# A change to a kernel

A Trainium2 kernel in Tile. Each change is traced through the code before it is run; then its result is given, and at the end why.

## The inputs

From the reference program:

~~~python
D_MODEL = 2048
BATCH = 1
SEQ = 256
DEPTH = 1
MEM_LEN = 256
D_FF = 256 * math.ceil(8 * D_MODEL / 3 / 256)
BRANCH_WIDTH = D_MODEL // 2
N_BRANCH = 3
CONV_WIDTH = BRANCH_WIDTH
CONV_K = 3
NSA_HEAD_DIM = 64
NSA_HEADS = BRANCH_WIDTH // NSA_HEAD_DIM
NSA_GROUPS = 4
NSA_HPG = NSA_HEADS // NSA_GROUPS
NSA_KV = NSA_GROUPS * NSA_HEAD_DIM
CMP_LEN = 32
CMP_STRIDE = 16
CMP_HIDDEN = 4 * NSA_HEAD_DIM
SLC_LEN = 64
SLC_TOP = 16
WIN = 512
Q_BLOCK = 128
MEM_HEADS = 4
MEM_HEAD_DIM = BRANCH_WIDTH // MEM_HEADS
EPS = 1e-6
NEG_INF = -1e30
FORCE_SCORE = 1e9
IN_SPLITS = (CONV_WIDTH, CONV_WIDTH, CONV_WIDTH,
             NSA_HEADS * NSA_HEAD_DIM,
             6 * NSA_KV,
             3 * NSA_HEADS,
             MEM_HEADS * MEM_HEAD_DIM,
             N_BRANCH * D_MODEL)
D_IN = sum(IN_SPLITS)
kernel_name = 'hybrid_conv_nsa_mem_macaron'
~~~

The reference program's inputs, by name, type and shape:

~~~text
x: float32 [1, 256, 2048]
mem: float32 [1, 256, 2048]
ffn1_norm: float32 [1, 2048]
ffn1_w_gate: float32 [1, 2048, 5632]
ffn1_w_up: float32 [1, 2048, 5632]
ffn1_w_down: float32 [1, 5632, 2048]
mix_norm: float32 [1, 2048]
mem_norm: float32 [1, 2048]
w_in: float32 [1, 2048, 12848]
conv_w: float32 [1, 3, 1024]
nsa_q_norm: float32 [1, 64]
nsa_kc_norm: float32 [1, 64]
nsa_ks_norm: float32 [1, 64]
nsa_kw_norm: float32 [1, 64]
cmp_pe_k: float32 [1, 32, 64]
cmp_w1_k: float32 [1, 2048, 256]
cmp_w2_k: float32 [1, 256, 64]
cmp_pe_v: float32 [1, 32, 64]
cmp_w1_v: float32 [1, 2048, 256]
cmp_w2_v: float32 [1, 256, 64]
w_mem_kv: float32 [1, 2048, 2048]
mem_q_norm: float32 [1, 256]
mem_k_norm: float32 [1, 256]
w_branch: float32 [1, 3, 1024, 2048]
w_o: float32 [1, 2048, 2048]
ffn2_norm: float32 [1, 2048]
ffn2_w_gate: float32 [1, 2048, 5632]
ffn2_w_up: float32 [1, 2048, 5632]
ffn2_w_down: float32 [1, 5632, 2048]
~~~

## The kernel

This version passes the check below. Parts that the changes do not touch are left out, as marked.

~~~python
from collections import deque
from contextlib import ExitStack
import numpy as np
import concourse.bass as bass
import concourse.tile as tile
# ... lines 6 to 11 stand in the diff
AX = mybir.AxisListType
P = 128
S = 256
KT = 16
D_MODEL = 2048
HID = 44
NQ = 4
HPQ = HID // NQ
CH = 8
EPS = 1e-6
# ... lines 22 to 24 left out
def order(group, late):
    out = []
    if late == "k":
        n = len(group[0])
        out = [(j, kts[i], i == 0, i == n - 1) for i in range(n) for j, kts in enumerate(group)]
    elif late:
        for j, kts in enumerate(group):
            out += [(j, k, i == 0, False) for i, k in enumerate(kts[:len(kts) - late])]
        for j, kts in enumerate(group):
            rest = kts[len(kts) - late:]
            out += [(j, k, False, i == late - 1) for i, k in enumerate(rest)]
    else:
        for j, kts in enumerate(group):
            out += [(j, k, i == 0, i == len(kts) - 1) for i, k in enumerate(kts)]
    return out
ALLK = list(range(KT))
def plan_mem():
    gs = [([("kv", f, ALLK) for f in range(4)], "k")]
    return gs + [([("kv", 2 * p, ALLK), ("kv", 2 * p + 1, ALLK)], 0) for p in range(2, 8)]
def plan_ffn():
    gs = []
    for q in range(NQ):
        for f in range(q * HPQ, (q + 1) * HPQ):
            gs.append(([("gate", f, ALLK), ("up", f, ALLK)], 2 if f == 0 else 0))
        ks = list(range(q * HPQ, (q + 1) * HPQ))
        for p in range(8):
            gs.append(([("down", 2 * p, ks), ("down", 2 * p + 1, ks)], 1 if p == 0 else 0))
    return gs
def plan_mix():
    gs = []
    for p in range(4):
        gs.append(([("qm", 2 * p, ALLK), ("qm", 2 * p + 1, ALLK)], 2 if p == 0 else 0))
    for i in range(0, 8, 2):
        gs.append(([("c", i, ALLK), ("u", i, ALLK)], 0))
        gs.append(([("c", i + 1, ALLK), ("u", i + 1, ALLK)], 0))
        gs.append(([("b", i, ALLK), ("b", i + 1, ALLK)], 0))
    for n in (0, 2, 4, None, 1, 3, 5):
        gs.append(([("ng", 0, ALLK)] if n is None else [("nkv", 2 * n, ALLK), ("nkv", 2 * n + 1, ALLK)], 0))
    for p in range(4):
        gs.append(([("nq", 2 * p, ALLK), ("nq", 2 * p + 1, ALLK)], 0))
    for br in (0, 2, 1):
        for d in range(KT):
            gs.append(([("gm%d" % br, d, ALLK), ("wb%d" % br, d, list(range(8)))], 0))
# ... lines 68 to 73 stand in the diff
NFIRST = 64
# ... lines 75 to 101 stand in the diff
        nc.scalar.activation(self.wh[:, :w], raw[:, :w], AF.Copy)
        nc.vector.tensor_tensor(self.wl[:, :w], raw[:, :w], self.wh[:, :w].bitcast(F32), op=ALU.subtract)
class Trunk:
    def __init__(self, ctx, tc, a):
        self.tc, self.nc, self.a = tc, tc.nc, a
        pool = lambda name, **k: ctx.enter_context(tc.tile_pool(name=name, **k))
        self.cp = pool("cp", bufs=1)
        self.xs = pool("xs", bufs=16)
        self.hp = pool("hp", bufs=16)
        self.wp = pool("wp", bufs=4)
        self.tp = pool("tp", bufs=2)
        self.sm = pool("sm", bufs=2)
        PS = bass.MemoryType.PSUM
        self.psw = pool("psw", bufs=2, space=PS)
        self.psa = pool("psa", bufs=1, space=PS)
        self.gains = self.cp.tile([P, NFIRST], F32, name="gains")
# ... lines 118 to 123 stand in the diff
        v = self.nc.vector
# ... lines 125 to 132 stand in the diff
        if lo >= NFIRST:
            src, lo, hi = self.par, lo - NFIRST, hi - NFIRST
        return src[:, lo:hi] if i is None else src[:, lo + i:lo + i + n]
    @property
    def ident(self):
        return self.p("ident")
    def spawn(self, gen):
        if self.step(gen):
            self.active.append(gen)
    @staticmethod
    def step(gen):
        return next(gen, StopIteration) is not StopIteration
    def tick(self):
        self.active = [g for g in self.active if self.step(g)]
        if self.queue:
            self.spawn(self.queue.popleft())
# ... lines 149 to 157 stand in the diff
            if before:
# ... lines 159 to 172 stand in the diff
        nc.vector.tensor_tensor(t[:, part], ps[:, part, :S], t[:, part], op=ALU.add)
        return t
    def split(self, src, pool=None, tag="h", scale=None):
        nc = self.nc
        h = (pool or self.hp).tile([P, 2, S], F32R, name=tag, tag=tag)
        if scale is None:
            nc.scalar.activation(h[:, 0, :], src, AF.Copy)
            nc.vector.tensor_tensor(h[:, 1, :], src, h[:, 0, :].bitcast(F32), op=ALU.subtract)
        else:
            nc.scalar.activation(h[:, 0, :], src, AF.Copy, scale=scale)
# ... lines 183 to 212 stand in the diff
            yield
            ps = self.psa.tile([P, 512], F32, name="prb", tag="pt", bufs=2)
            for tt in range(2):
                nc.tensor.transpose(ps[:, tt * P:(tt + 1) * P], r[:, tt:tt + 1].to_broadcast([P, P]), self.ident)
            nc.vector.tensor_copy(rb, ps[:, :S])
        return r, rb, side()
    def both(self, rb):
        return rb.unsqueeze(1).to_broadcast([P, 2, S])
    def head_scale(self, ps, out, r, width, post):
        nc = self.nc
        n = out.shape[2]
        rr = self.sm.tile([P, 2, 2], F32, name="rr", tag="rr")
        nc.vector.scalar_tensor_tensor(rr[:, 0, :], r, 1.0 / width, r, op0=ALU.mult, op1=ALU.mult)
        nc.vector.tensor_scalar(rr[:, 1, :], r, post, None, op0=ALU.mult)
        t = self.sm.tile([P, 2, n], F32, name="hs", tag="hs%d" % n)
# ... lines 228 to 245 stand in the diff
        ps = self.psa.tile([P, 512], F32, name="pstat", tag="pt", bufs=2)
        for tt in range(2):
            for j in range(2):
                c = 4 * tt + 2 * j
                nc.tensor.matmul(ps[:, c:c + 2], sq[:, j, tt * P:(tt + 1) * P], self.p("half"), start=True, stop=True)
        return ps[:, 0:8].rearrange("p (t o) -> p t o", t=2)
    def to_tokens(self, t, out):
        nc = self.nc
        ps = self.psa.tile([P, 512], F32, name="ptok", tag="pt", bufs=2)
        for tt in range(2):
            for j in range(2):
                c = (2 * tt + j) * P
                nc.tensor.transpose(ps[:, c:c + P], t[:, j, tt * P:(tt + 1) * P], self.ident)
        nc.scalar.activation(out, ps.rearrange("p (t j f) -> p t j f", t=2, j=2), AF.Copy)
    def ffn(self, stream, Xs, rb, xp, finish, ticks=0, tail=None):
        nc = self.nc
        plan = iter(plan_ffn())
        for q in range(NQ):
            H = {}
            for f in range(q * HPQ, (q + 1) * HPQ):
                t = self.evac(self.proj(stream, *next(plan), [Xs, Xs], ticks if f == 0 else 0))
                nc.vector.tensor_tensor(t, t, self.both(rb), op=ALU.mult)
                s = self.tp.tile([P, S], F32, name="s", tag="s", bufs=3)
                nc.scalar.activation(s, t[:, 0, :], AF.Silu)
# ... lines 270 to 292 stand in the diff
            nc.tensor.transpose(pb[:, tt * P:(tt + 1) * P], ck[:, tt, :].to_broadcast([P, P]), self.ident)
        for j in range(2):
            nc.vector.scalar_tensor_tensor(k[:, j, :], t[:, j, :], self.gg[:, 3 + j:4 + j], pb[:, :S],
                                           op0=ALU.mult, op1=ALU.mult)
    def values(self, t, rb, v):
        self.nc.vector.tensor_tensor(t, t, self.both(rb), op=ALU.mult)
        yield
# ... lines 300 to 322 stand in the diff
            if h == 2:
                for n in range(2):
                    self.spawn(self.mem_key(ts[n], n, r, km[n]))
            t = self.evac(ps)
            self.spawn(self.mem_key(t, h, r, km[h]) if h < 4 else self.values(t, rb, vm[h - 4]))
            if h < 6:
                for pr in (2 * h - 4, 2 * h - 3):
                    x = x1.tile([P, 2, S], F32, name="x1_%d" % pr)
                    nc.sync.dma_start(x, a["xT"][:, 2 * pr:2 * pr + 2, :])
                    if pr == 0:
                        self.norm_begin()
                    xp.append(x)
                    Xs += self.norm_pair(x, pr, "g1", self.xs, "xs")
            if h == 6:
                r1, rb1, side = self.norm_end()
# ... lines 338 to 346 stand in the diff
        for qt in range(2):
            for j in range(2):
                nc.tensor.matmul(ps[:, qt, :], qm[h][:, j, qt * P:(qt + 1) * P], km[h][:, j, :],
                                 start=j == 0, stop=j == 1)
# ... lines 351 to 357 stand in the diff
                                 accum_out=ssum[:, qt:qt + 1])
        f = self.sm.tile([P, 2], F32, name="f", tag="f")
        nc.vector.reciprocal(f, ssum)
        for qt in range(2):
            nc.vector.tensor_scalar(L[:, qt, :], L[:, qt, :], f[:, qt:qt + 1], None, op0=ALU.mult)
        yield
        pt = self.psa.tile([P, 2, S], F32, name="pt", tag="pt", bufs=2)
        for qt in range(2):
            for mt in range(2):
                nc.tensor.transpose(pt[:, mt, qt * P:(qt + 1) * P], L[:, qt, mt * P:(mt + 1) * P], self.ident)
        T = self.ap.tile([P, 2, S], F32, name="T", tag="T", bufs=2)
        nc.scalar.activation(T, pt, AF.Copy)
        yield
        o = self.psa.tile([P, 2, S], F32, name="o", tag="o")
        for j in range(2):
            for mt in range(2):
                nc.tensor.matmul(o[:, j, :], vm[h][:, mt, j, :], T[:, mt, :], start=mt == 0, stop=mt == 1)
        for j in range(2):
            out[2 * h + j] = self.split(o[:, j, :])
    def nsa_key(self, t, r, gain, out):
        nc = self.nc
# ... lines 379 to 385 stand in the diff
        pb = self.psa.tile([P, 512], F32, name="pckb", tag="pt", bufs=2)
        for j in range(2):
            for tt in range(2):
                nc.tensor.transpose(pb[:, j * S + tt * P:j * S + (tt + 1) * P],
                                    cw[:, tt, 2 * j:2 * j + 2, :].rearrange("p h d -> p (h d)"), self.ident)
        nc.vector.scalar_tensor_tensor(out, t, gain, pb.rearrange("p (j n) -> p j n", j=2), op0=ALU.mult, op1=ALU.mult)
# ... lines 392 to 398 stand in the diff
        yield
        pg = self.psa.tile([P, 2, S], F32, name="pg", tag="pt", bufs=2)
        for tt in range(2):
            nc.tensor.transpose(pg[:, tt, 0:P], t[:, 0, tt * P:(tt + 1) * P], self.ident)
        Gf = G.rearrange("p t h b -> p t (h b)")
        nc.scalar.activation(Gf, pg[:, :, 0:48], AF.Exp, scale=-1.0)
        nc.vector.tensor_scalar(Gf, Gf, 1.0, None, op0=ALU.add)
        nc.vector.reciprocal(Gf, Gf)
        nc.vector.tensor_tensor(G[:, :, :, 0], G[:, :, :, 0],
                                self.p("rowok").unsqueeze(2).to_broadcast([P, 2, 16]), op=ALU.mult)
    def compress(self, t, rb, kind, w1, finish):
        nc = self.nc
        nc.vector.tensor_tensor(t, t, self.both(rb), op=ALU.mult)
        E = self.ep.tile([P, 4, S], F32, name="E" + kind, tag="E")
        Ev = E.rearrange("p (a g) n -> p a g n", g=2)
        for g in range(2):
            nc.gpsimd.dma_start(Ev[0:64, :, g, :], t[64 * g:64 * g + 64, :, :])
            nc.gpsimd.dma_start(Ev[64:128, :, g, 0:S - 1], t[64 * g:64 * g + 64, :, 1:S])
        yield
        R = self.ep.tile([P, 16, 4, 15], F32, name="R" + kind, tag="R")
        E5 = E.rearrange("p g (m l o) -> p l g m o", l=8, o=2)
        for hf in range(2):
            pev = self.p("pe" + kind, 8 * hf, 8).unsqueeze(2).unsqueeze(3).to_broadcast([P, 8, 4, 15])
            nc.vector.tensor_tensor(R[:, 8 * hf:8 * hf + 8], E5[:, :, :, hf:hf + 15, 0], pev, op=ALU.add)
        ps = self.psa.tile([P, 2, S], F32, name="phid", tag="o")
        for f in range(2):
            w = self.ep.tile([P, KT, P], F32, name="w1", tag="w1")
            nc.sync.dma_start(w, w1[:, f])
            yield
            for k in ALLK:
                nc.tensor.matmul(ps[:, f, :60], w[:, k, :], R[:, k].rearrange("p g n -> p (g n)"),
                                 start=k == 0, stop=k == 15)
        hid = self.ap.tile([P, 2, 60], F32, name="hid", tag="hid", bufs=1)
        e = self.ap.tile([P, 2, 60], F32, name="hexp", tag="hexp", bufs=1)
        nc.scalar.activation(e, ps[:, :, :60], AF.Exp, scale=-1.0)
        nc.vector.tensor_scalar(e, e, 1.0, None, op0=ALU.add)
        nc.vector.reciprocal(e, e)
        nc.vector.tensor_tensor(hid, ps[:, :, :60], e, op=ALU.mult)
        yield
        yield from finish(hid.rearrange("p f (g n) -> p f g n", g=4))
    def comp_keys(self, hid, out):
        nc = self.nc
        ps = self.psa.tile([P, 512], F32, name="pkc", tag="pt", bufs=2)
        hv = hid.rearrange("p f (a g) n -> p f a g n", g=2)
        for g in range(2):
            for f in range(2):
# ... lines 445 to 459 stand in the diff
        ps = self.psa.tile([P, 4, 64], F32, name="pvc", tag="pt", bufs=2)
        for i in range(4):
            for g in range(4):
                for f in range(2):
                    nc.tensor.matmul(ps[32 * i:32 * i + 15, g, :], hid[:, f, g, :], self.p("w2v", 64 * f, 64),
                                     start=f == 0, stop=f == 1, tile_position=(0, 32 * i))
        for i in range(4):
            nc.vector.tensor_copy(out[32 * i:32 * i + 15, i], ps[32 * i:32 * i + 15])
        return
        yield
    def comp_attention(self, a, g, Q, CQ, kc, G, Pp, ptc):
        nc = self.nc
        ps = self.psa.tile([P, 512], F32, name="scc", tag="sc")
        pv = ps[:, :120].rearrange("p (t i n) -> p t i n", t=2, i=4)
        sl = slice(64 * g, 64 * g + 64)
        for i in range(4):
            for tt in range(2):
                nc.tensor.matmul(pv[:, tt, i, :], Q[2 * a + i // 2][sl, i % 2, tt * P:(tt + 1) * P], kc[sl, a, :],
                                 start=True, stop=True)
        shp = [P, 2, 4, 15]
        L = self.ap.tile(shp, F32, name="Lc", tag="Lc", bufs=2)
        nc.vector.tensor_tensor(L, pv, CQ[a][:, :, :, g].unsqueeze(3).to_broadcast(shp), op=ALU.mult)
        cm = self.p("cmask").rearrange("p (t n) -> p t n", t=2).unsqueeze(2).to_broadcast(shp)
        nc.vector.tensor_tensor(L, L, cm, op=ALU.min)
        m = self.sm.tile([P, 2, 4], F32, name="mc", tag="mc")
        nc.vector.tensor_reduce(m, L, axis=AX.X, op=ALU.max)
        nc.vector.tensor_tensor(L, L, m.unsqueeze(3).to_broadcast(shp), op=ALU.subtract)
        nc.scalar.activation(L, L, AF.Exp)
        s = self.sm.tile([P, 2, 4], F32, name="scm", tag="scm")
        nc.vector.tensor_reduce(s, L, axis=AX.X, op=ALU.add)
        nc.vector.reciprocal(s, s)
        h0 = 8 * a + 4 * g
        nc.vector.tensor_tensor(s, s, G[:, :, h0:h0 + 4, 0], op=ALU.mult)
        nc.vector.tensor_tensor(Pp[:, :, :, 0:15], L, s.unsqueeze(3).to_broadcast(shp), op=ALU.mult)
        yield
        pt = self.psa.tile([P, 512], F32, name="ptc", tag="pt", bufs=2)
        for tt in range(2):
            nc.tensor.transpose(pt[:, tt * P:(tt + 1) * P], Pp[:, tt].rearrange("p i n -> p (i n)"), self.ident)
        ptc[a, g] = self.yp.tile([P, S], F32, name="ptc%d%d" % (a, g), tag="ptc%d" % g)
        nc.vector.tensor_copy(ptc[a, g], pt[:, :S])
    def causal_unit(self, j, g, br, Q, CQ, k, v, G, begin, end):
        nc = self.nc
        a, i, jj = j // 4, j % 4, j % 2
        q, c = Q[j // 2], CQ[a]
        head = 8 * a + 4 * g + i
        sl = slice(64 * g, 64 * g + 64)
# ... lines 506 to 512 stand in the diff
        for qt, mk in ((0, self.p("mask", P, P)), (1, self.p("mask"))):
            nc.vector.scalar_tensor_tensor(L[:, cols[qt]], ps[:, cols[qt]], c[:, qt, i, g:g + 1], mk,
                                           op0=ALU.mult, op1=ALU.min)
        for qt in range(2):
            nc.vector.tensor_reduce(nm[:, qt:qt + 1], L[:, cols[qt]], axis=AX.X, op=ALU.max, negate=True)
        for qt in range(2):
            nc.scalar.activation(L[:, cols[qt]], L[:, cols[qt]], AF.Exp, bias=nm[:, qt:qt + 1],
# ... lines 520 to 522 left out
        nc.vector.tensor_tensor(f, f, G[:, :, head, br], op=ALU.mult)
        for qt in range(2):
            nc.vector.tensor_scalar(L[:, cols[qt]], L[:, cols[qt]], f[:, qt:qt + 1], None, op0=ALU.mult)
        yield
        pt = self.psa.tile([P, 512], F32, name="pt", tag="pt", bufs=2)
        for n in range(3):
            nc.tensor.transpose(pt[:, n * P:(n + 1) * P], L[:, n * P:(n + 1) * P], self.ident)
        T = self.ap.tile([P, 512], F32, name="T", tag="T", bufs=2)
        nc.scalar.activation(T[:, :3 * P], pt[:, :3 * P], AF.Copy)
        yield
# ... lines 533 to 536 left out
    def nsa_pair(self, j, Q, cq, kv, vcz, ptc, G, out):
        nc = self.nc
        state = {"o": None, "n": 0}
        def begin():
            if state["o"] is None:
                o = state["o"] = self.psa.tile([P, 512], F32, name="on", tag="o")
                for g in range(2):
                    nc.tensor.matmul(o[64 * g:64 * g + 64, 0:S], vcz[:, j % 4, 2 * (j // 4) + g, :], ptc[j // 4, g],
# ... lines 545 to 553 left out
    def run(self):
        nc, tc, a = self.nc, self.tc, self.a
        kvs = ExitStack()
        kvp = kvs.enter_context(tc.tile_pool(name="kvp", bufs=1))
        with tc.tile_pool(name="x1", bufs=1, side="right") as x1:
            km, vm, xp, Xs, rb = self.mem_kv(kvp, x1)
# ... lines 560 to 566 left out
            self.drain()
        Xs = Xn
        r, rb, side = self.norm_end()
        self.spawn(side)
        st = Stream(self, a["w_mix"], plan_mix())
        plan = iter(plan_mix())
# ... lines 573 to 584 left out
        self.queue.extend(self.mem_head(h, qm, cq, km, vm, Ym) for h in range(4))
        Yc = []
        for i0 in range(0, 8, 2):
            zs = []
            for i in (i0, i0 + 1):
                t = self.evac(self.proj(st, *next(plan), [Xs, Xs], 1))
                nc.vector.tensor_tensor(t, t, self.both(rb), op=ALU.mult)
                nc.vector.tensor_tensor(t[:, 0, :], t[:, 0, :], t[:, 1, :], op=ALU.mult)
                y = self.tp.tile([P, S], F32, name="yc", tag="s", bufs=3)
                w = lambda k: self.p("conv", 3 * i + k)
                nc.vector.tensor_scalar(y, t[:, 0, :], w(2), None, op0=ALU.mult)
                for k in (1, 0):
                    n = S - (2 - k)
                    nc.vector.scalar_tensor_tensor(y[:, 2 - k:], t[:, 0, :n], w(k), y[:, 2 - k:],
                                                   op0=ALU.mult, op1=ALU.add)
                zs.append(y)
            t = self.evac(self.proj(st, *next(plan), [Xs, Xs], 1))
            nc.vector.tensor_tensor(t, t, self.both(rb), op=ALU.mult)
            for j in range(2):
                nc.vector.tensor_tensor(zs[j], zs[j], t[:, j, :], op=ALU.mult)
                Yc.append(self.split(zs[j]))
        self.drain()
# ... lines 607 to 609 left out
        np_ = self.yp = npool.enter_context(tc.tile_pool(name="np", bufs=1))
        group = lambda ticks=2: self.evac(self.proj(st, *next(plan), [Xs, Xs], ticks))
        with tc.tile_pool(name="ep", bufs=1, side="right") as self.ep:
            vcz = np_.tile([P, 4, 4, 64], F32, name="vcz")
            nc.gpsimd.memset(vcz, 0.0)
# ... lines 615 to 620 left out
            kw = np_.tile([P, 2, S], F32, name="kw")
            vs = np_.tile([P, 2, 2, P], F32, name="vs")
            vw = np_.tile([P, 2, 2, P], F32, name="vw")
            self.spawn(self.compress(group(), rb, "k", a["w1k"], lambda hid: self.comp_keys(hid, kc)))
            self.spawn(self.nsa_key(group(), r, self.gg[:, 1:2], ks))
# ... lines 626 to 634 stand in the diff
            def queries():
                p = len(Q)
                q = np_.tile([P, 2, S], F32, name="nq%d" % p)
                self.evac(self.proj(st, *next(plan), [Xs, Xs], 2), t=q)
                if p % 2 == 0:
                    CQ.append(np_.tile([P, 2, 4, 2], F32, name="cq%d" % p))
                c = CQ[-1][:, :, 2 * (p % 2):2 * (p % 2) + 2, :].rearrange("p t i g -> p t (i g)")
                self.spawn(self.nsa_query(q, r, c))
# ... lines 643 to 649 stand in the diff
        kv = ((1, ks, vs), (2, kw, vw))
        for ga in range(2):
            for g in range(2):
                self.queue.append(self.comp_attention(ga, g, Q, CQ, kc, G, pps[g], ptc))
            for j in range(4 * ga, 4 * ga + 4):
                self.nsa_pair(j, Q, CQ, kv, vcz, ptc, G, Yn)
        queries()
        queries()
        merged = [mgp.tile([P, S], F32, name="mg%d" % d) for d in range(KT)]
        Mg = []
        for bi, Y in enumerate((Yc, Ym, Yn)):
            if bi == 2:
                self.drain()
            for d in range(KT):
                ticks = 0 if bi == 2 else 2 if d % 4 == 3 else 1
                t = self.evac(self.proj(st, *next(plan), [Xs, Y], ticks))
                nc.vector.tensor_tensor(t[:, 0, :], t[:, 0, :], rb, op=ALU.mult)
                s = self.tp.tile([P, S], F32, name="th", tag="s", bufs=3)
                nc.scalar.activation(s, t[:, 0, :], AF.Tanh, scale=0.5)
                dst = merged[d] if bi == 0 else s
                nc.vector.scalar_tensor_tensor(dst, s, 1.0, t[:, 1, :], op0=ALU.add, op1=ALU.mult)
                if bi:
                    nc.vector.tensor_tensor(merged[d], merged[d], s, op=ALU.add)
                if bi == 2:
                    Mg.append(self.split(merged[d], scale=0.5))
        mg.__exit__(None, None, None)
        npool.close()
        aps.close()
        with tc.tile_pool(name="x2", bufs=1, side="right") as x2p:
            Xs, xp = [], []
# ... lines 680 to 686 stand in the diff
                xp.append(x)
                Xs += self.norm_pair(x, pr, "g2", self.xs, "xs")
            r, rb, side = self.norm_end()
            self.spawn(side)
            def store(pr, x, part):
                nc.sync.dma_start(a["out"][:, 2 * pr + part.start:2 * pr + part.stop, :], x[:, part])
            self.ffn(Stream(self, a["w_ffn2"], plan_ffn()), Xs, rb, xp, store, ticks=4, tail=True)
# ... lines 694 to 710 stand in the diff
    sh = m.shape
    m = m.reshape(sh[:axis] + (2, 2, 4, 64) + sh[axis + 1:])
    return np.swapaxes(m, axis + 1, axis + 2).reshape(sh)
def _arrays(i):
    z = {k: np.asarray(v)[0] for k, v in i.items()}
    feat = lambda m: np.ascontiguousarray(m.T.reshape(KT, P, S).transpose(1, 0, 2))
# ... lines 717 to 725 left out
    hidden = lambda m: np.ascontiguousarray(m.reshape(KT, P, 2, P).transpose(1, 2, 0, 3))
    par = np.zeros((P, NPAR), np.float32)
    def put(name, m):
        lo, hi = PAR[name]
        par[:, lo:hi] = m.reshape(P, hi - lo)
    for name, src in (("g1", "ffn1_norm"), ("gmix", "mix_norm"), ("gmem", "mem_norm"), ("g2", "ffn2_norm")):
        put(name, z[src].reshape(KT, P).T)
    put("conv", z["conv_w"].reshape(3, 8, P).transpose(2, 1, 0))
    for name, src in (("nq", "nsa_q_norm"), ("nkc", "nsa_kc_norm"), ("nks", "nsa_ks_norm"), ("nkw", "nsa_kw_norm")):
        put(name, np.concatenate([z[src], z[src]]))
    put("pek", z["cmp_pe_k"].reshape(16, P).T)
    put("pev", z["cmp_pe_v"].reshape(16, P).T)
    put("mq", z["mem_q_norm"].reshape(2, P).T)
    put("mk", z["mem_k_norm"].reshape(2, P).T)
    put("w2k", z["cmp_w2_k"].reshape(2, P, 64).transpose(1, 0, 2))
    put("w2v", z["cmp_w2_v"].reshape(2, P, 64).transpose(1, 0, 2))
    q = np.arange(P)
    put("ident", np.eye(P, dtype=np.float32))
# ... lines 744 to 755 stand in the diff
            "w_ffn2": _pack(ffn(2), plan_ffn())}
def build(nc, shapes):
    a = {k: nc.dram_tensor(k, s, F32, kind="ExternalInput").ap() for k, s in shapes.items()}
    a["out"] = nc.dram_tensor("out_0_dram", (P, KT, S), F32, kind="ExternalOutput").ap()
    a["xspill"] = nc.dram_tensor("xspill", (P, KT, S), F32, kind="Internal").ap()
    with tile.TileContext(nc) as tc:
        kernel_body(tc, a)
def kernel(**inputs):
    import concourse.bacc as _bacc
    from concourse.bass_utils import run_bass_kernel_spmd as _run
# ... lines 766 to 770 left out
    return np.ascontiguousarray(got.transpose(2, 1, 0).reshape(1, S, D_MODEL))
~~~

## The check

Each version is built for the chip and then run in the instruction-level simulator with its race detector on. The run must end, and the outputs must be finite and agree with the reference within bounds. A version can fail by a data race, a semaphore race, a deadlock, NaN or inf, wrong values, a read of memory that it has not written, or a refusal by the build. The simulator fills memory that was never written with NaN and refuses most reads of bytes that still belong to an earlier tile. Tile gives a tile its slot at its first write; tiles of one tag take their slots in the order in which the code first writes them, while other ready work may be reordered; a deadlock over slots is found when the kernel is built.

## Change 1, to the kernel above

~~~diff
--- before.py
+++ after.py
@@ -6,6 +6,7 @@
 from concourse import mybir
 from concourse._compat import with_exitstack
 F32 = mybir.dt.float32
+BF16 = mybir.dt.bfloat16
 F32R = mybir.dt.float32r
 AF = mybir.ActivationFunctionType
 ALU = mybir.AluOpType
@@ -68,6 +69,13 @@
     for p in range(8):
         gs.append(([("wo", 2 * p, ALLK), ("wo", 2 * p + 1, ALLK)], 2 if p == 0 else 0))
     return gs
+def cuts(n, ramp=()):
+    out, at = [], 0
+    for w in ramp:
+        out.append((at, w))
+        at += w
+    return out + [(i, min(CH, n - i)) for i in range(at, n, CH)]
+RAMP = (2, 2, 4)
 def tiles_of(plan):
     return [(g[j][0], g[j][1], k) for g, late in plan for j, k, _, _ in order([m[2] for m in g], late)]
 PAR = {}
@@ -75,27 +83,29 @@
 _n = 0
 for _name, _w in (("g1", 16), ("gmix", 16), ("gmem", 16), ("g2", 16), ("conv", 24), ("nq", 1), ("nkc", 1), ("nks", 1),
                   ("nkw", 1), ("pek", 16), ("pev", 16), ("mq", 2), ("mk", 2), ("w2k", 128), ("w2v", 128),
-                  ("ident", 128), ("mask", 256), ("ones", 2), ("half", 2), ("block", 128), ("cmask", 30), ("rowok", 2)):
+                  ("ident", 128), ("mask", 256), ("ones", 2), ("half", 2), ("cmask", 30), ("rowok", 2)):
     PAR[_name] = (_n, _n + _w)
     _n += _w
 NPAR = _n
 class Stream:
-    def __init__(self, K, ap, plan):
+    def __init__(self, K, ap, plan, ramp=()):
         self.K, self.ap, self.want, self.i = K, ap, tiles_of(plan), 0
+        self.cuts = deque(cuts(len(self.want), ramp))
+        self.at, self.n = 0, 0
     def next(self, what):
         assert self.want[self.i] == what, (self.want[self.i], what)
-        c, o = divmod(self.i, CH)
-        if o == 0:
-            self.fetch(c)
+        if self.i == self.at + self.n:
+            self.fetch()
+        o = self.i - self.at
         self.i += 1
         s = slice(o * P, (o + 1) * P)
         return self.wh[:, s], self.wl[:, s]
-    def fetch(self, c):
+    def fetch(self):
         K, nc = self.K, self.K.nc
-        n = min(CH, len(self.want) - c * CH)
-        w = n * P
+        self.at, self.n = self.cuts.popleft()
+        w = self.n * P
         raw = K.wp.tile([P, CH * P], F32, name="wraw", tag="wraw", bufs=4)
-        src = bass.AP(tensor=self.ap.tensor, offset=self.ap.offset + c * CH * P * P, ap=[[w, P], [1, w]])
+        src = bass.AP(tensor=self.ap.tensor, offset=self.ap.offset + self.at * P * P, ap=[[w, P], [1, w]])
         nc.sync.dma_start(raw[:, :w], src)
         self.wh = K.wp.tile([P, CH * P], F32R, name="whi", tag="whi", bufs=4)
         self.wl = K.wp.tile([P, CH * P], F32R, name="wlo", tag="wlo", bufs=4)
@@ -118,6 +128,14 @@
         self.nc.sync.dma_start(self.gains, a["par"][:, :NFIRST])
         self.par = self.cp.tile([P, NPAR - NFIRST], F32, name="par")
         self.active, self.queue = [], deque()
+        self.mhalf = self.cp.tile([P, 32], F32, name="mhalf")
+        self.nc.vector.memset(self.mhalf[:, :16], -0.5)
+        self.nc.scalar.activation(self.mhalf[:, 16:], self.mhalf[:, :16], AF.Copy)
+        z = self.tp.tile([P, 2, 512], BF16, name="zero", tag="t", bufs=3)
+        self.nc.vector.memset(z, 0.0)
+        w = self.psa.tile([P, 512], F32, name="warm", tag="pt", bufs=2)
+        for _ in range(9):
+            self.nc.tensor.matmul(w, z[:, 0, :P], z[:, 1, :], start=True, stop=True)
     def consts(self):
         self.nc.sync.dma_start(self.par, self.a["par"][:, NFIRST:])
         self.gg = self.cp.tile([P, 5], F32, name="gg")
@@ -125,8 +143,6 @@
         for n, (x, y) in enumerate((("nkc", "nq"), ("nks", "nq"), ("nkw", "nq"))):
             v.tensor_tensor(self.gg[:, n:n + 1], self.p(x), self.p(y), op=ALU.mult)
         v.tensor_tensor(self.gg[:, 3:5], self.p("mk"), self.p("mq"), op=ALU.mult)
-        self.mhalf = self.cp.tile([P, 32], F32, name="mhalf")
-        v.memset(self.mhalf, -0.5)
     def p(self, name, i=None, n=1):
         lo, hi = PAR[name]
         src = self.gains
@@ -149,9 +165,11 @@
     def drain(self):
         while self.active or self.queue:
             self.tick()
-    def proj(self, stream, group, late, X, ticks=0, before=None):
-        nc = self.nc
-        pss = [self.psw.tile([P, 2, 512], F32, name="psw", tag="psw") for _ in range((len(group) + 1) // 2)]
+    def proj(self, stream, group, late, X, ticks=0, before=None, fold=False):
+        nc = self.nc
+        pw = self.psw.tile([P, 2, 512], F32, name="psw", tag="psw")
+        pss = [pw[:, 0, :], pw[:, 1, :]]
+        pss += [self.psa.tile([P, 512], F32, name="pso", tag=tag) for tag in ("sc", "o")[:len(group) - 2]]
         seq = order([m[2] for m in group], late)
         at = [len(seq) * (n + 1) // ticks - 1 for n in range(ticks)]
         for n, (j, k, first, last) in enumerate(seq):
@@ -159,14 +177,19 @@
                 before(j, k)
             wh, wl = stream.next((group[j][0], group[j][1], k))
             x = X[j][k]
-            ps = pss[j // 2]
-            nc.tensor.matmul(ps[:, j % 2, :], wh, x.rearrange("p a n -> p (a n)"), start=first, stop=False)
-            nc.tensor.matmul(ps[:, j % 2, :S], wl, x[:, 0, :], start=False, stop=last)
+            ps = pss[j]
+            if fold:
+                for n2 in range(2):
+                    nc.tensor.matmul(ps[:, :S], wh, x[:, n2, :], start=first and n2 == 0, stop=False)
+            else:
+                nc.tensor.matmul(ps, wh, x.rearrange("p a n -> p (a n)"), start=first, stop=False)
+            nc.tensor.matmul(ps[:, :S], wl, x[:, 0, :], start=False, stop=last)
             if n in at:
                 self.tick()
-        return pss if len(pss) > 1 else pss[0]
+        return [pw] + pss[2:]
     def evac(self, ps, t=None, part=slice(0, 2)):
         nc = self.nc
+        ps = ps[0]
         if t is None:
             t = self.tp.tile([P, 2, S], F32, name="t", tag="t", bufs=3)
         nc.scalar.activation(t[:, part], ps[:, part, S:], AF.Copy)
@@ -183,30 +206,33 @@
             nc.vector.scalar_tensor_tensor(h[:, 1, :], src, scale, h[:, 0, :].bitcast(F32), op0=ALU.mult, op1=ALU.subtract)
         return h
     def norm_begin(self):
-        self.acc, self.accn = None, 0
-    def norm_pair(self, x, pr, gain, pool, tag):
-        nc = self.nc
-        sq = self.tp.tile([P, 2, S], F32, name="sq", tag="sq")
-        nc.scalar.activation(sq, x, AF.Square)
-        if self.accn == 0:
+        self.acc = None
+    def norm_parts(self, x, pr, gain, pool, tag):
+        return [self.split(x[:, j, :], pool, tag, scale=self.p(gain, 2 * pr + j)) for j in range(2)]
+    def norm_sum(self, x):
+        nc = self.nc
+        sq = self.squares(x)
+        if self.acc is None:
             self.acc = self.tp.tile([P, 2, S], F32, name="acc", tag="acc", bufs=1)
             nc.vector.tensor_copy(self.acc, sq)
         else:
             nc.vector.tensor_tensor(self.acc, self.acc, sq, op=ALU.add)
-        self.accn += 1
-        return [self.split(x[:, j, :], pool, tag, scale=self.p(gain, 2 * pr + j)) for j in range(2)]
+    def norm_pair(self, x, pr, gain, pool, tag):
+        parts = self.norm_parts(x, pr, gain, pool, tag)
+        self.norm_sum(x)
+        return parts
     def norm_end(self):
         nc = self.nc
         r = self.sm.tile([P, 2], F32, name="rtok", tag="rtok")
         rb = self.tp.tile([P, S], F32, name="rb", tag="rb")
         acc = self.acc
         def side():
+            nc.vector.tensor_tensor(acc[:, 0, :], acc[:, 0, :], acc[:, 1, :], op=ALU.add)
             yield
             ps = self.psa.tile([P, 512], F32, name="pstat", tag="pt", bufs=2)
             for tt in range(2):
-                for j in range(2):
-                    nc.tensor.matmul(ps[:, 2 * tt:2 * tt + 2], acc[:, j, tt * P:(tt + 1) * P], self.p("ones"),
-                                     start=j == 0, stop=j == 1)
+                nc.tensor.matmul(ps[:, 2 * tt:2 * tt + 2], acc[:, 0, tt * P:(tt + 1) * P], self.p("ones"),
+                                 start=True, stop=True)
             nc.vector.tensor_scalar(r, ps[:, 0:4].rearrange("p (t o) -> p t o", o=2)[:, :, 0], 1.0 / D_MODEL, EPS,
                                     op0=ALU.mult, op1=ALU.add)
             nc.gpsimd.tensor_tensor(r, r, self.mhalf[:, :2], op=ALU.pow)
@@ -228,18 +254,20 @@
         nc.vector.tensor_tensor(t, ps, rr[:, 0, :].unsqueeze(2).to_broadcast([P, 2, n]), op=ALU.mult)
         nc.vector.tensor_scalar(t, t, EPS, None, op0=ALU.add)
         nc.gpsimd.tensor_tensor(t, t, self.mhalf[:, :2 * n].rearrange("p (a b) -> p a b", a=2), op=ALU.pow)
+        yield
         nc.vector.tensor_tensor(out, t, rr[:, 1, :].unsqueeze(2).to_broadcast([P, 2, n]), op=ALU.mult)
-    def squares(self, t):
+    def squares(self, t, fold=False):
         sq = self.tp.tile([P, 2, S], F32, name="sq", tag="sq")
         self.nc.scalar.activation(sq, t, AF.Square)
+        if fold:
+            self.nc.vector.tensor_tensor(sq[:, 0, :], sq[:, 0, :], sq[:, 1, :], op=ALU.add)
         return sq
     def wide_stats(self, sq):
         nc = self.nc
         ps = self.psa.tile([P, 512], F32, name="pstat", tag="pt", bufs=2)
         for tt in range(2):
-            for j in range(2):
-                nc.tensor.matmul(ps[:, 2 * tt:2 * tt + 2], sq[:, j, tt * P:(tt + 1) * P], self.p("ones"),
-                                 start=j == 0, stop=j == 1)
+            nc.tensor.matmul(ps[:, 2 * tt:2 * tt + 2], sq[:, 0, tt * P:(tt + 1) * P], self.p("ones"),
+                             start=True, stop=True)
         return ps[:, 0:4].rearrange("p (t o) -> p t o", o=2)[:, :, 0:1]
     def half_stats(self, sq):
         nc = self.nc
@@ -270,23 +298,20 @@
                 nc.vector.tensor_tensor(s, s, t[:, 1, :], op=ALU.mult)
                 H[f] = self.split(s)
             for pr in range(8):
-                ps = self.proj(stream, *next(plan), [H, H])
-                parts = [slice(0, 2)]
-                t = None
-                if tail and q == NQ - 1 and pr == 7:
-                    parts = [slice(0, 1), slice(1, 2)]
-                for part in parts:
-                    t = self.evac(ps, t, part)
+                last = tail and q == NQ - 1 and pr == 7
+                ps = self.proj(stream, *next(plan), [H, H], fold=last)
+                for part in [slice(0, 1), slice(1, 2)] if last else [slice(0, 2)]:
+                    t = ps[0][:, :, :S] if last else self.evac(ps)
                     nc.vector.scalar_tensor_tensor(xp[pr][:, part], t[:, part], 0.5, xp[pr][:, part],
                                                    op0=ALU.mult, op1=ALU.add)
                     if q == NQ - 1:
                         finish(pr, xp[pr], part)
     def mem_key(self, t, h, r, k):
         nc = self.nc
-        sq = self.squares(t)
+        sq = self.squares(t, True)
         yield
         ck = self.sm.tile([P, 2, 1], F32, name="ck", tag="ckm")
-        self.head_scale(self.wide_stats(sq), ck, r, 256.0, 1.0)
+        yield from self.head_scale(self.wide_stats(sq), ck, r, 256.0, 1.0)
         yield
         pb = self.psa.tile([P, 512], F32, name="pckb", tag="pt", bufs=2)
         for tt in range(2):
@@ -300,23 +325,31 @@
         self.to_tokens(t, v)
     def mem_kv(self, kvp, x1):
         nc, a = self.nc, self.a
-        M = {}
+        M, xs = {}, []
         self.norm_begin()
         def load(j, k):
             if k not in M:
-                x = self.tp.tile([P, 2, S], F32, name="xin", tag="xin", bufs=2)
+                x = self.tp.tile([P, 2, S], F32, name="xin", tag="xin", bufs=3)
                 nc.sync.dma_start(x, a["memT"][:, k:k + 2, :])
-                M[k], M[k + 1] = self.norm_pair(x, k // 2, "gmem", self.hp, "h")
-                if k == 2:
+                M[k], M[k + 1] = self.norm_parts(x, k // 2, "gmem", self.hp, "h")
+                xs.append(x)
+                if k == 6:
                     self.consts()
-        st = Stream(self, a["w_mem"], plan_mem())
+                if k >= 4:
+                    self.norm_sum(xs.pop(0))
+        st = Stream(self, a["w_mem"], plan_mem(), RAMP)
         plan = iter(plan_mem())
         pss = self.proj(st, *next(plan), [M] * 4, before=load)
+        for x in xs:
+            self.norm_sum(x)
         r, rb, side = self.norm_end()
         self.spawn(side)
         km = [kvp.tile([P, 2, S], F32, name="km%d" % h) for h in range(4)]
         vm = [kvp.tile([P, 2, 2, P], F32, name="vm%d" % h) for h in range(4)]
-        ts = [self.evac(ps) for ps in pss]
+        ts = [self.evac(pss), self.tp.tile([P, 2, S], F32, name="t", tag="t", bufs=3)]
+        for j in range(2):
+            nc.scalar.activation(ts[1][:, j, :], pss[1 + j][:, S:], AF.Copy)
+            nc.vector.tensor_tensor(ts[1][:, j, :], pss[1 + j][:, :S], ts[1][:, j, :], op=ALU.add)
         xp, Xs = [], []
         for h in range(2, 8):
             ps = self.proj(st, *next(plan), [M, M], 3)
@@ -338,9 +371,9 @@
                 self.spawn(side)
         return km, vm, xp, Xs, rb1
     def mem_query(self, q, r, c):
-        sq = self.squares(q)
-        yield
-        self.head_scale(self.wide_stats(sq), c, r, 256.0, 1.0 / 16)
+        sq = self.squares(q, True)
+        yield
+        yield from self.head_scale(self.wide_stats(sq), c, r, 256.0, 1.0 / 16)
     def mem_head(self, h, qm, cq, km, vm, out):
         nc = self.nc
         ps = self.psa.tile([P, 2, S], F32, name="sc", tag="sc")
@@ -351,7 +384,7 @@
         nb = self.sm.tile([P, 2], F32, name="nb", tag="nb")
         nc.vector.tensor_reduce(nb, ps, axis=AX.X, op=ALU.max, negate=True)
         nc.vector.tensor_tensor(nb, nb, cq[h][:, :, 0], op=ALU.mult)
-        L = self.ap.tile([P, 2, S], F32, name="Lm", tag="L", bufs=3)
+        L = self.ap.tile([P, 2, S], F32, name="Lm", tag="L", bufs=2)
         ssum = self.sm.tile([P, 2], F32, name="ssum", tag="ssum")
         for qt in range(2):
             nc.scalar.activation(L[:, qt, :], ps[:, qt, :], AF.Exp, bias=nb[:, qt:qt + 1], scale=cq[h][:, qt, :],
@@ -379,7 +412,7 @@
         sq = self.squares(t)
         yield
         c = self.sm.tile([P, 2, 4], F32, name="ckn", tag="ckn")
-        self.head_scale(self.half_stats(sq), c, r, 64.0, 1.0)
+        yield from self.head_scale(self.half_stats(sq), c, r, 64.0, 1.0)
         cw = self.tp.tile([P, 2, 4, 64], F32, name="cw", tag="sq")
         nc.vector.tensor_copy(cw, c.unsqueeze(3).to_broadcast([P, 2, 4, 64]))
         yield
@@ -392,7 +425,7 @@
     def nsa_query(self, q, r, c):
         sq = self.squares(q)
         yield
-        self.head_scale(self.half_stats(sq), c, r, 64.0, 1.0 / 8)
+        yield from self.head_scale(self.half_stats(sq), c, r, 64.0, 1.0 / 8)
     def nsa_gates(self, t, rb, G):
         nc = self.nc
         nc.vector.tensor_tensor(t[:, 0, :], t[:, 0, :], rb, op=ALU.mult)
@@ -445,15 +478,22 @@
                 nc.tensor.matmul(ps[64 * g:64 * g + 64, 0:30].rearrange("p (a n) -> p a n", a=2),
                                  self.p("w2k", 64 * f, 64), hv[:, f, :, g, :], start=f == 0, stop=f == 1)
         sq = self.ap.tile([P, 30], F32, name="ksq", tag="ksq", bufs=1)
+        c = self.ap.tile([30, 2], F32, name="kcs", tag="kcs", bufs=1)
+        cw = self.ap.tile([30, 2, 64], F32, name="kcw", tag="kcw", bufs=1)
         kr = self.ap.tile([P, 30], F32, name="kr", tag="kr", bufs=1)
         nc.scalar.activation(sq, ps[:, 0:30], AF.Square)
         nc.vector.tensor_copy(kr, ps[:, 0:30])
         yield
         p2 = self.psa.tile([P, 512], F32, name="pks", tag="pt", bufs=2)
-        nc.tensor.matmul(p2[:, 0:30], self.p("block"), sq, start=True, stop=True)
-        nc.vector.tensor_scalar(sq, p2[:, 0:30], 1.0 / 64, EPS, op0=ALU.mult, op1=ALU.add)
-        nc.gpsimd.tensor_tensor(sq, sq, self.mhalf[:, :30], op=ALU.pow)
-        nc.vector.scalar_tensor_tensor(out.rearrange("p a n -> p (a n)"), kr, self.gg[:, 0:1], sq,
+        nc.tensor.matmul(p2[:30, 0:2], sq, self.p("half"), start=True, stop=True)
+        nc.vector.tensor_scalar(c, p2[:30, 0:2], 1.0 / 64, EPS, op0=ALU.mult, op1=ALU.add)
+        nc.gpsimd.tensor_tensor(c, c, self.mhalf[:30, :2], op=ALU.pow)
+        yield
+        nc.vector.tensor_copy(cw, c.unsqueeze(2).to_broadcast([30, 2, 64]))
+        yield
+        p3 = self.psa.tile([P, 512], F32, name="pkw", tag="pt", bufs=2)
+        nc.tensor.transpose(p3[:, :30], cw.rearrange("p g d -> p (g d)"), self.p("ident")[:30, :30])
+        nc.vector.scalar_tensor_tensor(out.rearrange("p a n -> p (a n)"), kr, self.gg[:, 0:1], p3[:, :30],
                                        op0=ALU.mult, op1=ALU.mult)
     def comp_values(self, hid, out):
         nc = self.nc
@@ -506,7 +546,7 @@
         ps = self.psa.tile([P, 512], F32, name="sc", tag="sc")
         nc.tensor.matmul(ps[:, 0:P], q[sl, jj, 0:P], k[sl, a, 0:P], start=True, stop=True)
         nc.tensor.matmul(ps[:, P:3 * P], q[sl, jj, P:S], k[sl, a, :], start=True, stop=True)
-        L = self.ap.tile([P, 512], F32, name="L", tag="L", bufs=3)
+        L = self.ap.tile([P, 512], F32, name="L", tag="L", bufs=2)
         nm = self.sm.tile([P, 2], F32, name="nb", tag="nb")
         ssum = self.sm.tile([P, 2], F32, name="ssum", tag="ssum")
         cols = (slice(0, P), slice(P, 3 * P))
@@ -626,9 +666,8 @@
             self.spawn(self.nsa_key(group(), r, self.gg[:, 2:3], kw))
             t = self.evac(self.proj(st, *next(plan), [Xs], 2), part=slice(0, 1))
             self.spawn(self.nsa_gates(t, rb, G))
-            t = group()
-            self.drain()
-            self.spawn(self.compress(t, rb, "v", a["w1v"], lambda hid: self.comp_values(hid, vcz)))
+            cv = self.compress(group(), rb, "v", a["w1v"], lambda hid: self.comp_values(hid, vcz))
+            self.spawn(cv)
             self.spawn(self.values(group(), rb, vs))
             self.spawn(self.values(group(), rb, vw))
             Q, CQ = [], []
@@ -643,7 +682,8 @@
                 Q.append(q)
             queries()
             queries()
-            self.drain()
+            for _ in cv:
+                pass
         mg = tc.tile_pool(name="mg", bufs=1, side="right")
         mgp = mg.__enter__()
         ptc, Yn = {}, {}
@@ -680,7 +720,7 @@
             self.norm_begin()
             for pr in range(8):
                 x = x2p.tile([P, 2, S], F32, name="x2_%d" % pr)
-                xi = self.tp.tile([P, 2, S], F32, name="xin", tag="xin", bufs=2)
+                xi = self.tp.tile([P, 2, S], F32, name="xin", tag="xin", bufs=3)
                 nc.sync.dma_start(xi, a["xspill"][:, 2 * pr:2 * pr + 2, :])
                 t = self.evac(self.proj(st, *next(plan), [Mg, Mg]))
                 nc.vector.tensor_tensor(x, t, xi, op=ALU.add)
@@ -694,17 +734,16 @@
 @with_exitstack
 def kernel_body(ctx: ExitStack, tc: tile.TileContext, a):
     Trunk(ctx, tc, a).run()
-def _pack(mats, plan):
+def _pack(mats, plan, ramp=()):
     want = tiles_of(plan)
     four = {}
     for key, m in mats.items():
         k, f = m.shape
         four[key] = m.reshape(k // P, P, f // P, P)
     out = np.empty(len(want) * P * P, np.float32)
-    for c in range(0, len(want), CH):
-        n = min(CH, len(want) - c)
-        dst = out[c * P * P:(c + n) * P * P].reshape(P, n, P)
-        for i, (key, f, k) in enumerate(want[c:c + n]):
+    for at, n in cuts(len(want), ramp):
+        dst = out[at * P * P:(at + n) * P * P].reshape(P, n, P)
+        for i, (key, f, k) in enumerate(want[at:at + n]):
             dst[:, i, :] = four[key][k, :, f, :]
     return out
 def _heads(m, axis):
@@ -744,12 +783,11 @@
     put("mask", np.concatenate([np.full((P, P), BIG), np.where(q[None, :] <= q[:, None], BIG, NEG)], axis=1))
     put("ones", np.ones((P, 2)))
     put("half", (q[:, None] // 64 == np.arange(2)[None, :]) * 1.0)
-    put("block", (q[:, None] // 64 == q[None, :] // 64) * 1.0)
     tok = q[:, None] + P * np.arange(2)[None, :]
     put("cmask", np.where(16 * np.arange(15) + 31 <= tok[:, :, None], BIG, NEG))
     put("rowok", (tok >= 31) * 1.0)
     return {"xT": feat(z["x"]), "memT": feat(z["mem"]), "par": par,
-            "w_mem": _pack({"kv": z["w_mem_kv"]}, plan_mem()),
+            "w_mem": _pack({"kv": z["w_mem_kv"]}, plan_mem(), RAMP),
             "w_ffn1": _pack(ffn(1), plan_ffn()),
             "w_mix": _pack(mix, plan_mix()),
             "w1k": hidden(z["cmp_w1_k"]), "w1v": hidden(z["cmp_w1_v"]),
~~~

### Trace

1. The diff, in order.
- `BF16` is added. `cuts`/`RAMP` give variable chunk sizes. The "block" columns leave `PAR`.
- `Stream` fetches by `cuts`, and `_pack` does the same on the host.
- `__init__` builds `mhalf` earlier, adds a bf16 `zero` tile (tag "t") and nine warm matmuls (tag "pt").
- `proj` takes one `psw` tile plus "sc"/"o" banks, and gains `fold`. `evac` takes `ps[0]`.
- The norm is split into `norm_parts`/`norm_sum`. `side` folds `acc` before one matmul per token half.
- `head_scale` becomes a generator with a `yield` before its last write. `squares` can fold.
- The last ffn group reads PSUM directly. `mem_kv` uses xin bufs=3 and delayed sums.
- Tag "L" goes from 3 to 2 slots. `comp_keys` uses `half` and a transpose.
- In `run`, `self.drain()` before the value compress goes. The drain after the second `queries()` becomes `for _ in cv: pass`.

2. Do the packed chunks match the fetched ones? `w_mem` has 256 tiles. `cuts(256, (2,2,4))` gives (0,2), (2,2), (4,4), (8,8) … (248,8). Host and `Stream` both use RAMP for `w_mem` and none elsewhere. At `i=0`, `at+n=0` fetches; at i=2 it fetches again with o=0; at 255, o=7. The rows are `w = n*P` wide on both sides. They agree.

3. Are the warm-up operands legal? `zero` is 2·512·2 = 2048 B, equal to the other "t" tiles, and memset precedes its reads. The output is [128,512] fp32, one bank, as the Trainium skill's PSUM page requires. `mhalf[:, 16:]` is copied from columns 0 to 15, already set. This closes.

4. PSUM banks: psw 2×2, "pt" 2, "sc" 1, "o" 1 make 8. In the four-member group f0 and f1 lie in `pw`, f2 in "sc", f3 in "o", so each open accumulation group has its own bank and no `start` clears another's bits. `return [pw] + pss[2:]` gives `[pw, sc, o]`, and `pss[1 + j]` picks the last two. For the single "ng" group, `("sc","o")[:-1]` yields one "sc" tile that nothing writes; a tile gets its slot at first write, so none is taken.

5. Does `fold` sum the same terms? wh·x0 starts, wh·x1 and wl·x0 add, all into columns 0 to 255. `ps[0][:, :, :S]` reads exactly those, as the only PSUM input of a vector operation. Same sum as `evac`.

6. `load` with xin bufs=3: k=0 and 2 only append; k=4 pops x0; k=6 loads the fourth tile after x0's sum is written in code. After k=14 two tiles remain and the loop after `proj` sums them. `consts` at k=6 precedes the first use of `ones`. `acc` is folded in place, then one matmul gives the same total. Closed.

7. `comp_keys`: `sq` [128,30] against `half` [128,2] gives [30,2], the group sums. `cw[m,g,d]` transposes to `p3[p,m] = c[m, p//64]`, with a 30×30 identity. This equals what "block" gave. GpSimd `pow` touches only SBUF. Operands start at partition 0. Legal.

8. Removed drain before the value compress: is "E", one slot, still held? The key compress is spawned after the first group and needs seven resumptions: R and w1, f=0, f=1 with hid, then four through `comp_keys`. The ks, kw, gate and cv groups tick 2+2+2+2 = 8 times. It is finished when the value compress starts.

9. `for _ in cv`: `cv` resumes during vs, vw and two `queries()`, 8 ticks; four suffice. The loop finds it exhausted, and the entry in `active` drops by `next(gen, StopIteration)`. But the old drain also finished everything else in `active`. What is still unfinished there? `values(vw)` and the second `nsa_query`.

10. Run the queries. `queries()` p=0 makes `cq0` and spawns `nsa_query` 0, which stops after `squares`. `queries()` p=1 ticks twice in its `proj`: query 0 first runs `half_stats` and `pow` and stops at the new `yield`, then writes its part, `CQ[0][:, :, 0:2, :]`. Query 1 is then spawned, and stops after `squares`. `CQ[0][:, :, 2:4, :]` is not written. No tick follows until the next `proj`.

11. The code then appends `comp_attention(0, 0, ...)` as the first queue entry; the earlier `self.drain()` after the conv loop emptied the queue, and no printed line between adds to it. The third `queries()` calls `proj(..., 2)`. Its first tick steps `active`: query 1 runs to `head_scale`'s `yield` after `pow`, without `nc.vector.tensor_tensor(out, t, rr[:, 1, :]...)`. The same tick then does `self.spawn(self.queue.popleft())`.

12. Does that first step read the missing part? `comp_attention` runs to its own `yield`, including `nc.vector.tensor_tensor(L, pv, CQ[a][:, :, :, g]...)`. With a=0 it reads all four i, so i=2 and 3 as well. The only writer of those columns comes in the second tick, later in code. The dependency tracked is then a write after a read, so the write waits behind this read. The bytes were never written as `cq0`: either NaN fill or bytes of an earlier tile in that space.

13. Could another writer supply them? `cq0` is a fresh `np_` tile; no memset of it is printed, and its creation and only writes are in `queries`. Columns 2:4 have the p=1 query alone. Under the old code the drain wrote them first. The suspicion stands.

14. The remaining place: `mem_head` reads `cq[h]` after a similarly longer `mem_query`; the tick counts of the qm groups are left out, so nothing is decided there. Tag "L" at two slots and the xin growth of 2048 B cancel in size.

15. Weighed: the read of `CQ[0][:, :, 2:4, 0]` before its write is fixed by the code's order and holds on every schedule. The other places traced close. The forecast is a read of bytes never written under that tile, with NaN in the logits as the alternative symptom.

Verdict before the run: it reads memory that it has not written, or goes out of bounds (chance of passing: 5 in 100).

### Result

The version read memory that it had not written, or went out of bounds.

~~~text
RuntimeError: Attempt to read data for sbuf tensor cq0_10425 (id: 1599) accessed memory that's potentially conflicting with
  - qm0_7721 (line 619, id: 1198)
~~~

## Trying a fix

Steps 10 to 13 found this fault. `cq0_10425` (id 1599) is the NSA tile whose columns 2:4 `comp_attention` reads first; `qm0_7721` (line 619, id 1198) is the earlier tile whose bytes still lie there. The second query has to finish before the queue is filled.

~~~diff
--- before.py
+++ after.py
@@ -679,10 +679,13 @@
                     CQ.append(np_.tile([P, 2, 4, 2], F32, name="cq%d" % p))
                 c = CQ[-1][:, :, 2 * (p % 2):2 * (p % 2) + 2, :].rearrange("p t i g -> p t (i g)")
-                self.spawn(self.nsa_query(q, r, c))
+                nq = self.nsa_query(q, r, c)
+                self.spawn(nq)
                 Q.append(q)
+                return nq
             queries()
-            queries()
-            for _ in cv:
-                pass
+            nq = queries()
+            for gen in (cv, nq):
+                for _ in gen:
+                    pass
         mg = tc.tile_pool(name="mg", bufs=1, side="right")
         mgp = mg.__enter__()
~~~

Running the returned generator to its end writes `CQ[0][:, :, 2:4, :]` before `comp_attention` is queued; the first query already ended within two ticks. The spent entry leaves `active` at the next tick. Queries 2 and 3 likely finish well before `comp_attention(1, ...)` is popped. No tile or slot is added. The remaining risk is a later fault that the stopped run hid, in the attention with two "L" slots or the folded tail; a pass is likely. Chance of passing: 84 in 100.

The patched version passed the check.

The run confirms the order fault and shows no second one; the patched version was not run on a chip. The patch cures it, giving up what stood between the second query's steps and, for that query, the split at the new `yield`. "has to finish before the queue is filled" is too strong: before `comp_attention` first runs is enough. The forecast for queries 2 and 3 guesses at left-out lines of `nsa_pair`.

## Why change 1 failed

The rule comes from the code: a generator's write exists only once a step of that generator reaches it, at its spawn, in a later tick or in a loop that runs it. Before the change `head_scale` wrote `out` in the same resumption as the `pow`, and `self.drain()` ended that query before any attention was queued.

A chip would be harmed: the emitted code puts the read before the write, so the logits would be scaled by leftover bytes.

The trace in hindsight. Steps 10 to 12 decided it: the tick count, then the read of all four i before the second write.

Step 9 is false in "What is still unfinished there? `values(vw)` and the second `nsa_query`". `values` has one `yield`; it is spawned before both `queries()`, whose four ticks follow, and it ends in the first of them. Of the two named, only the second `nsa_query` is unfinished.

The result settles step 12's "either NaN fill or bytes of an earlier tile": they were an earlier tile's. Step 14 left `mem_head` open because the qm lines are left out; the patched version keeps that code and passes the check.

To carry over. When a generator gains a `yield` before its last write and a full drain is narrowed to one generator, count the resumptions each other active generator still needs against the tick in which the first queued reader starts.
